# A change to a kernel

A Trainium2 kernel in raw Bass. Each change is traced through the code before it is run; then its result is given, and at the end why.

## The inputs

From the reference program:

~~~python
D_MODEL = 1024
BATCH = 1
SEQ = 256
DEPTH = 2
CHUNK = 64
N_BRANCH = 3
POOL_GROUPS = 4
POOL_GW = 128
POOL_W = POOL_GROUPS * POOL_GW
POOL_WINDOWS = (2, 4, 8, 16)
ML_HEADS = 4
ML_DH = 128
ML_W = ML_HEADS * ML_DH
CONV_W = 4
FOX_HEADS = 8
FOX_DH = 64
FOX_W = FOX_HEADS * FOX_DH
Q_BLOCK = 128
D_FF = 2816
N_EXPERTS = 8
TOP_K = 2
D_FF_EXPERT = 3584
MOE_BLOCK = 128
NORM_EPS = 1e-6
IN_SIZES = (POOL_W, ML_W, ML_W, ML_W, ML_W, ML_HEADS, ML_HEADS, FOX_W, FOX_W, FOX_W, FOX_HEADS, N_BRANCH * D_MODEL)
IN_W = sum(IN_SIZES)
N_DENSE = (DEPTH + 1) // 2
N_MOE = DEPTH // 2
DEPTH_2 = 1
HEAD_DIM = 64
RWKV_HEADS = 6
RWKV_W = RWKV_HEADS * HEAD_DIM
D_DECAY_LORA = 64
D_AAA_LORA = 64
D_GATE_LORA = 128
RWKV_SPLITS = (RWKV_W, RWKV_W, RWKV_W, D_DECAY_LORA, D_AAA_LORA, D_GATE_LORA)
RWKV_COLS = sum(RWKV_SPLITS)
GN_EPS = 64e-5
NSA_Q_HEADS = 6
NSA_KV_GROUPS = 2
NSA_Q_PER_KV = NSA_Q_HEADS // NSA_KV_GROUPS
NSA_W = NSA_Q_HEADS * HEAD_DIM
NSA_N_BRANCH = 3
CMP_LEN = 32
def setup_inputs(seed=0):
    out = dict(first_inputs(seed))
    for name, value in second_inputs(seed + 1).items():
        if name != "x":
            out[name + "_2"] = value
    return out
def setup_inputs(seed=0):
    import zlib
    import numpy as np
    out = dict(_drawn_inputs(seed))
    spreads = {}
    factors = {'ml_b_i': 64.0,
     'post_mix_norm_2': 3.577,
     'pre_ffn_norm_2': 3.566,
     'post_ffn_norm_2': 18.462,
     'rw_k_k_2': 27.071,
     'rw_k_a_2': 4.239,
     'rw_gn_w_2': 4.492,
     'rw_gn_b_2': 5.612,
     'cmp_pe_k_2': 64.0,
     'cmp_pe_v_2': 8.0,
     's5_lam_re_2': 64.0,
     's5_lam_im_2': 26.096,
     's5_log_dt_2': 27.136,
     's5_b_re_2': 37.088,
     's5_b_im_2': 36.808,
     's5_c_re_2': 35.6,
     's5_c_im_2': 36.2,
     'conv_b_2': 3.63,
     'ple_norm_2': 35.787}
    for name, (base, spread) in spreads.items():
        noise = np.random.default_rng([zlib.crc32(name.encode()), seed]).standard_normal(out[name].shape)
        drawn = base * np.exp(spread * noise) if base else spread * noise
        out[name] = __import__('jax').numpy.asarray(drawn.astype(out[name].dtype))
    for name, factor in factors.items():
        out[name] = (out[name] * factor).astype(out[name].dtype)
    return out
~~~

## The kernel

This version passes the check below. Parts that the changes do not touch are left out, as marked.

~~~python
from contextlib import ExitStack
import numpy as np
import concourse.bass as bass
from concourse import mybir
F32 = mybir.dt.float32
I32 = mybir.dt.int32
ALU = mybir.AluOpType
ACT = mybir.ActivationFunctionType
AX = mybir.AxisListType
P = 128
T = 256
TT = T // P
D = 1024
KD = D // P
SLOTS = 7
# ... lines 16 to 21 left out
FOX_HEADS, FOX_DH = 8, 64
# ... lines 23 to 26 left out
RW_HEADS, HD, RW_W = 6, 64, 384
C2_WL, C2_GL, C2_Q, C2_KC, C2_KW, C2_G, C2_S5 = 1152, 1280, 1408, 1792, 2304, 2560, 2578
N_IN2 = 2834
CHUNK = 64
GN_EPS = 64e-5
NSA_HEADS = 6
# ... lines 33 to 36 left out
class Signal:
    def __init__(self, sem):
        self.sem, self.n = sem, 0
    def on(self, ins, by=1):
        ins.then_inc(self.sem, by)
        self.n += by
        return ins
# ... lines 44 to 46 left out
    def step(self, ins, signal=None):
        s = signal or self.own
        s.on(ins)
        self.e.wait_ge(s.sem, s.n)
    def wait(self, signal, n):
        self.e.wait_ge(signal.sem, n)
class Machine:
    def __init__(self, nc, a, ctx):
        self.nc, self.a, self.ctx = nc, a, ctx
        self.names = {}
        self.slots = SLOTS - 1
        sem = lambda name: ctx.enter_context(nc.semaphore(name))
# ... lines 59 to 64 stand in the diff
        self.dirty = [0, 0]
        self.plan, self.slot_of, self.load_no, self.last_use = [], [], [], []
# ... lines 67 to 74 left out
        self.bank = [ctx.enter_context(nc.psum_tensor(f"bank{i}", [P, 512], F32)) for i in range(8)]
# ... lines 76 to 80 left out
    def signals(self, n):
        got = self.pools[self.turn][self.taken:self.taken + n]
        self.taken += n
        assert len(got) == n, "more semaphores than a pool has"
        return [Signal(s) for s in got]
    def sem(self):
        return self.signals(1)[0].sem
# ... lines 88 to 131 left out
        ins = pe.matmul(out, lhsT, rhs, start=start, stop=stop, **kw)
# ... lines 133 to 229 left out
    m.xT = m.sb("xT", [P, KD, T])
# ... lines 231 to 239 left out
    m.eps = m.sb("eps", [P, 2])
# ... lines 241 to 246 left out
    m.at = {}
# ... lines 248 to 252 left out
        for t, table in enumerate(PARAM_ROWS):
# ... lines 254 to 341 left out
    for name, at, k in PARAM_ROWS[t]:
# ... lines 343 to 367 left out
def par(m, name, at=0, j=0, n=1):
    t, r = m.at[(name, at)]
    return m.param[:, t, r + j:r + j + n]
# ... lines 371 to 375 left out
        sq_ready, sum_ready, root_ready, wide_ready, spread, vchain = m.signals(6)
# ... lines 377 to 462 left out
        xg = m.ring[:, SLOTS - 1, 1024:1024 + KD * T].rearrange("p (k n) -> p k n", k=KD)
        rstd, wide = m.sb("norm_rstd", [P, T // 4], ctx=ctx), m.sb("norm_wide", [P, T], ctx=ctx)
        r = m.sb("norm_r", [P, T], ctx=ctx)
        sq_ready, xg_ready, sum_ready, root_ready, wide_ready, spread, r_ready, pair_ready, pair_out, vchain = m.signals(10)
# ... lines 467 to 564 left out
        bank = m.bank[6 + i % 2]
# ... lines 566 to 593 left out
        bank = self.m.bank[6 + i % 2]
# ... lines 595 to 660 left out
        one = m.sb(f"gate_one_{l}", [8, T], ctx=ctx)
# ... lines 662 to 910 left out
def attention(m, name, ctx, heads, put, fill=None, early=None):
    nc = m.nc
    n = len(heads)
    S = m.sb(f"S_{name}", [P, 2, 384], ctx=ctx)
    X = m.sb(f"X_{name}", [P, 2, 384], ctx=ctx)
# ... lines 916 to 918 left out
    sc_ready, vchain, s_ready, max_ready, x_ready, p_ready, pt_ready, pt_out, o_ready, o_out = m.signals(10)
# ... lines 920 to 1056 left out
    br_ready, sig_ready, br_out, ml_out, vchain, tile_done, pair_ready = m.signals(7)
# ... lines 1058 to 1173 left out
def gated_ffn(m, name, norm, l, keys, act_tile, act_tile_v, tail, extra_bufs, post=None, extra=None):
    nc = m.nc
    nf = D_FF // P
    pair_ready, sig_ready, act_ready, down_done, y_ready, vchain, achain = m.signals(7)
    sq_ready, xg_ready, x_ready, sum_ready, root_ready, wide_ready, spread, r_ready, scaled, h_ready = m.signals(10)
    with ExitStack() as ctx:
        xg = m.sb(f"{name}_xg", [P, KD, T], ctx=ctx)
# ... lines 1181 to 1187 left out
        with nc.Block() as block:
            @block.tensor
            def _(pe):
                slab = lambda which, f: m.slab(pe, (keys[which], f // 4 * 512))
                def down(f):
                    pe.wait_ge(act_ready.sem, f + 1)
                    w = slab(2, f)
                    for c in range(KD):
                        m.mm(pe, m.bank[4 + c // 2][:, (c % 2) * T:(c % 2 + 1) * T], w[:, f % 4, c * P:(c + 1) * P],
                             act[:, f % 4, :], f == 0 and c % 2 == 0, f == nf - 1, down_done if c == KD - 1 else None,
                             skip_group_check=True)
# ... lines 1199 to 1203 left out
                for f in range(nf):
# ... lines 1205 to 1208 left out
                    for h in range(2):
                        w = slab(h, f)
                        for k in range(KD):
                            if f == 0 and h == 0:
                                pe.wait_ge(xg_ready.sem, k + 1)
# ... lines 1214 to 1218 left out
                        if f == 0 and h == 0:
                            pe.wait_ge(sq_ready.sem, KD)
# ... lines 1221 to 1229 left out
            def _(act_e):
                k = Engine(act_e, achain.sem)
                root = lambda n: act_e.activation(rstd[:], m.bank[7][:, 0:T // 4], ACT.Sqrt, scale=1.0 / D,
                                                  bias=m.eps[:, 0:1]).then_inc(root_ready.sem, 1)
                if post:
                    root(0)
# ... lines 1236 to 1241 stand in the diff
                act_e.wait_ge(spread.sem, 2 if post else 1)
                act_e.activation(r[:], m.bank[6][:, 0:T], ACT.Copy).then_inc(r_ready.sem, 1)
                for f in range(nf):
                    act_tile(act_e, k, f, raw[:, f, :] if f < RAW_BLOCKS else m.bank[f % 4], gate[:, f % 2, :], bufs, sg)
            @block.vector
            def _(v):
                k = Engine(v, vchain.sem)
                def root(n):
# ... lines 1250 to 1252 left out
                if post:
                    root(1)
                    v.wait_ge(spread.sem, 1)
                for c in range(KD):
                    if post:
# ... lines 1258 to 1264 stand in the diff
                for f in range(nf):
                    if f >= 4:
# ... lines 1267 to 1274 left out
                    if f == 0:
                        for c in range(KD):
                            v.tensor_tensor(m.hT[:, c, :], xg[:, c, :], r[:], ALU.mult).then_inc(h_ready.sem, 1)
# ... lines 1278 to 1358 left out
        self.picked = spare[:, 2 * D:2 * D + GRP * T].rearrange("p (g n) -> p g n", g=GRP)
# ... lines 1360 to 1369 left out
        self.both = sb("both", [P, TT, 2, 8])
# ... lines 1371 to 1389 left out
class Prepared:
# ... lines 1391 to 1408 left out
        self.masks_done, self.step_size, self.turn_in, self.sines, self.gchain, self.vchain = self.m.signals(6)
# ... lines 1410 to 1423 left out
        k.step(g.affine_select(out=self.up, in_=self.up, compare_op=ALU.is_gt, fill=0.0, base=0,
                               pattern=[[1, P]], channel_multiplier=-1))
        k.step(g.affine_select(out=self.upi, in_=self.upi, compare_op=ALU.is_ge, fill=0.0, base=0,
                               pattern=[[1, P]], channel_multiplier=-1))
        k.step(g.affine_select(out=self.low, in_=self.low, compare_op=ALU.is_gt, fill=0.0, base=0,
                               pattern=[[-1, P]], channel_multiplier=1))
# ... lines 1430 to 1450 left out
    def scalar(self, act, part):
# ... lines 1452 to 1459 left out
        else:
            act.wait_ge(self.turn_in.sem, 1)
            act.activation(MAG, T1, ACT.Exp).then_inc(self.sines.sem, 1)
            act.activation(ABI, T0, ACT.Sin).then_inc(self.sines.sem, 1)
            act.activation(ABR, T3, ACT.Sin).then_inc(self.sines.sem, 1)
    def vector(self, v, part):
        m, NT, Bn, Bf, Cn, fib = self.m, self.NT, self.Bn, self.Bf, self.Cn, self.fib
        DT, MAG, TH, ABR, ABI, FR, FI, T0, T1, T2, T3, LR, LI = (self.pr[:, i, :] for i in range(13))
        k = Engine(v, self.vchain.sem)
# ... lines 1469 to 1519 left out
class Routes:
# ... lines 1521 to 1527 left out
    def start(self):
        self.vchain, self.gchain, self.consts, self.mask_ready, self.pos_ready, self.e_ready, self.top_ready, self.h_out, \
            self.first_sel, self.diag_ready, self.rb_ready, self.rb_out = self.m.signals(12)
def experts(m, x, prep, router, rt):
    nc = m.nc
    G, U, DN = m.bank[0:3], m.bank[3:6], m.bank[6:8]
    SC = [m.bank[i] for i in range(4)]
    chunk = lambda ap, cg, nb: ap.rearrange("p (b c r) -> p c b r", c=4, r=32)[:, cg]
# ... lines 1536 to 1543 stand in the diff
    a = m.a
    def count(eng):
        eng.wait_ge(steps_ready.sem, 1)
        return eng.value_load(x.steps[0:1, 3 * N_STEPS:3 * N_STEPS + 1], min_val=1, max_val=N_STEPS)
    half = GRP * 2
    with nc.Block() as block:
        @block.tensor
        def _(pe):
            def locate(e):
                pe.wait_ge(token_ready.sem, 1)
# ... lines 1554 to 1565 left out
            def expand(key, e, w, banks, ready, q0=0, q1=KD // 2):
                nb = waves(e)[w][1]
                for q in range(q0, q1):
                    s = m.slab(pe, (key, e, w, q))
                    for kk in range(2):
                        k = 2 * q + kk
                        for g in range(GRP):
                            for cg in range(4):
                                end = k == KD - 1 and g == GRP - 1 and cg == 3
                                m.mm(pe, banks[g][32 * cg:32 * cg + 32, 0:32 * nb], x.he[:, e % 2, g, k, :],
                                     chunk(s[:, kk, :], cg, nb), k == 0, k == KD - 1, ready if end else None,
                                     skip_group_check=True)
                    m.done_with_slab()
            def contract(e, w):
                nb = waves(e)[w][1]
                for b in range(nb):
                    s = m.slab(pe, ("ed", e, w, b // 4))
                    for g in range(GRP):
                        for cg in range(4):
                            first, last = w == 0 and b == 0, w == 1 and b == nb - 1
                            end = last and g == GRP - 1 and cg == 3
                            m.mm(pe, DN[g // 2][32 * cg:32 * cg + 32, (g % 2) * T:(g % 2 + 1) * T], x.actT[w][:, g, b, :],
                                 s[:, b % 4, cg * T:(cg + 1) * T], first and g % 2 == 0, last, d_done if end else None,
                                 skip_group_check=True)
                    if b % 4 == 3 or b == nb - 1:
                        m.done_with_slab()
            def bring():
                pe.wait_ge(weighed.sem, 2)
# ... lines 1594 to 1983 left out
class Second:
# ... lines 1985 to 2006 left out
        self.at, n = {}, 0
# ... lines 2008 to 2021 left out
    def project(self):
        m, at, slot = self.m, self.at, self.slot
# ... lines 2024 to 2026 left out
        xg1, xg, sq1, sq2 = slot(5, 0, KD, T), self.gates[:, 0:KD, :], mixT, rw[:, 0:KD, :]
# ... lines 2028 to 2038 left out
        with ExitStack() as ctx:
# ... lines 2040 to 2052 left out
            with m.nc.Block() as block:
# ... lines 2054 to 2254 left out
                def _(v):
# ... lines 2256 to 2315 left out
                    v.wait_ge(s_ready.sem, 1)
# ... lines 2317 to 2342 left out
                    v.wait_ge(o_ready.sem, 1)
# ... lines 2344 to 2346 left out
                def _(g_):
                    c = Engine(g_, gchain.sem)
# ... lines 2349 to 2370 left out
                    for x in range(2):
                        name = ("cmp_pe_k_2", "cmp_pe_v_2")[x]
                        for gr in range(2):
                            for e in range(2):
                                rows_ = slice(64 * e, 64 * e + 64)
# ... lines 2376 to 2393 left out
    def attend(self):
        m, slot = self.m, self.slot
        rw, av, t3, q, kv, vtok, gb, mixT = self.rw, self.av, self.t3, self.q, self.kv, self.vtok, self.gb, self.mixT
        self.rho, self.kappa, vch = rw[:, 0:3, :], rw[:, 3:6, :], rw[:, 6:9, :]
        self.beta, self.alpha = av, t3
        bonus = mixT[:, 0:3, :]
        LT, X, XT, PP = (slot(2, 768 * i, 12, CHUNK) for i in range(4))
        self.XT, self.LT, self.X, self.PP = XT, LT, X, PP
        self.KT, self.QB, self.QK = slot(2, 3072, 12, CHUNK), slot(4, 0, 12, CHUNK), slot(4, 768, 12, CHUNK)
        LM = [slot(3, 2048 + 768 * i, 12, CHUNK) for i in range(2)]
        Sc, Xs, PT = (slot(4, 1536 + 768 * i, 2, 384) for i in range(3))
        self.bt, self.kt = slot(5, 2304, TT, RW_W), slot(5, 3072, TT, RW_W)
        self.table = slot(6, 0, 2, self.NT, T)
        self.wglu = m.hT[:, 4:8, :].rearrange("p (k a) n -> p k (a n)", k=2)
        n_heads = 2 * NSA_HEADS
        LEVELS = 5
        sb = lambda name, *shape: m.sb(f"sec_{name}", [P, *shape], ctx=self.ctx)[:]
        self.vt = sb("v_tok", TT, RW_W)
        with ExitStack() as ctx:
            sb = lambda name, *shape: m.sb(f"sec_{name}", [P, *shape], ctx=ctx)[:]
            ob, rounds = sb("branches", NSA_HEADS, T), slot(3, 3584, 2, T)
# ... lines 2415 to 2421 stand in the diff
            out_of = lambda b, rows_, w: m.bank[b][rows_, 0:384].rearrange("p (b w) -> p b w", w=w)
            R2 = (slice(0, 64), slice(64, 128))
            turns = [(src, dst, t) for src, dst in ((self.beta, self.bt), (self.kappa, self.kt)) for t in range(TT)]
            with m.nc.Block() as block:
                @block.tensor
                def _(pe):
                    def products(keys, queries, bank0):
                        for p in range(3):
                            for t in range(TT):
                                for c in range(2):
                                    tok = slice(t * P + c * CHUNK, t * P + (c + 1) * CHUNK)
# ... lines 2433 to 2437 left out
                    def scores(i):
                        h, br = i % NSA_HEADS, i // NSA_HEADS
                        hp = R2[h % 2]
                        key = 2 + br + (0 if h // 3 == h % 2 else 4)
                        if i >= 2:
                            pe.wait_ge(s_ready.sem, i - 1)
# ... lines 2444 to 2447 left out
                    def turn(i):
                        pe.wait_ge(sm_ready.sem, i + 1)
                        if i:
                            pe.wait_ge(pt_out.sem, i)
# ... lines 2452 to 2454 left out
                    def values(i):
# ... lines 2456 to 2458 left out
                        pe.wait_ge(pt_out.sem, i + 1)
                        if i >= 2:
                            pe.wait_ge(o_out.sem, i // 2)
                        pe.matmul(o[:, 0:T], v[:, 0, :], PT[:, i % 2, 0:T], start=True, stop=True)
                        o_ready.on(pe.matmul(o[:, P:T], v[:, 1, :], PT[:, i % 2, T:384], start=False, stop=True,
                                             skip_group_check=True))
# ... lines 2465 to 2469 left out
                    def late_round(n):
# ... lines 2471 to 2479 left out
                        elif n <= 5:
                            if n == 5:
                                pe.wait_ge(late_out.sem, 5)
                            else:
                                pe.wait_ge(late_in.sem, 1)
# ... lines 2485 to 2514 left out
                    for n in range(1, LEVELS + 2):
# ... lines 2516 to 2522 left out
                        else:
                            pe.wait_ge(xt_out.sem, 2 * LEVELS)
# ... lines 2525 to 2554 left out
                def _(v):
# ... lines 2556 to 2569 left out
                    def divide(i):
                        b = i % 2
                        v.wait_ge(e_ready.sem, 2 * (i + 1))
# ... lines 2573 to 2575 left out
                    def late_shift(u):
                        x, mu = (vch[:, u - 1, :], 5 + u) if u else (rw[:, 2, :], 2)
                        v.wait_ge(late_out.sem, u + 1)
# ... lines 2579 to 2593 left out
                    for n in range(1, LEVELS + 2):
# ... lines 2595 to 2614 left out
                        v.wait_ge(o_ready.sem, 2 * n)
# ... lines 2616 to 2621 left out
                    v.wait_ge(late_out.sem, 6)
                    v.tensor_tensor(self.sw, vch, bonus, ALU.mult)
                @block.scalar
                def _(act):
                    def powers(i):
                        b = i % 2
                        act.wait_ge(max_ready.sem, i + 1)
                        if i >= 2:
                            act.wait_ge(pt_ready.sem, i - 1)
                        e_ready.on(act.activation(Xs[:, b, 0:P], Sc[:, b, 0:P], ACT.Exp, bias=mx[:, b, 0:1], accum_out=sm[:, b, 0:1]))
                        e_ready.on(act.activation(Xs[:, b, P:384], Sc[:, b, P:384], ACT.Exp, bias=mx[:, b, 1:2], accum_out=sm[:, b, 1:2]))
                    def turn_out(i):
                        act.wait_ge(pt_ready.sem, i + 1)
                        if i >= 2:
                            act.wait_ge(o_ready.sem, i - 1)
                        pt_out.on(act.activation(PT[:, i % 2, :], m.bank[2][:, 0:384], ACT.Copy))
                    def late_copy(u, bank):
                        act.wait_ge(late_ready.sem, u + 1)
                        if u >= 2:
                            act.wait_ge(late_in.sem, u - 1)
                        late_out.on(act.activation(late[:, u % 2, 1:], m.bank[bank][:, 0:T], ACT.Copy))
                    for i, (src, dst, t) in enumerate(turns):
                        act.wait_ge(turned.sem, i + 1)
                        turned_out.on(act.activation(dst[:, t, :], m.bank[4 + i % 4][:, 0:RW_W], ACT.Copy,
                                                     scale=-1.0 if src is self.beta else 1.0))
# ... lines 2647 to 2650 left out
                    for n in range(1, LEVELS + 2):
# ... lines 2652 to 2663 left out
                        if n == 4:
                            act.wait_ge(late_ready.sem, 5)
                            act.activation(self.us[:, 0, :], m.bank[6][:, 0:T], ACT.Copy)
                            act.activation(bonus[:, 0:2, :], m.bank[7][:].rearrange("p (a n) -> p a n", a=2), ACT.Copy)
                            late_out.on(act.activation(bonus[:, 2, :], m.bank[6][:, T:2 * T], ACT.Copy))
# ... lines 2669 to 2674 stand in the diff
                @block.gpsimd
                def _(g):
                    k = Engine(g, gchain.sem)
                    k.step(g.memset(PP, 0.0))
                    g.wait_ge(mat_out.sem, 2)
                    def angles(j):
                        part, c = j // 4, 2 * (j % 4)
                        x = self.table[:, part, c:c + 2, :]
                        for t in range(2):
                            k.step(g.tensor_scalar(x[:, t, :], self.tcol, self.TURN[:, c + t:c + t + 1], (0.0, 0.25)[part],
# ... lines 2685 to 2691 stand in the diff
                            angles(2 * n - 5)
                            g.wait_ge(p_ready.sem, n - 2)
# ... lines 2694 to 2696 left out
                    for j in range(NSA_HEADS):
                        p = j % 3
                        g.wait_ge(o_out.sem, j + 1)
# ... lines 2700 to 2704 left out
    def scan(self):
        m, slot, NT, table, us, mixT = self.m, self.slot, self.NT, self.table, self.us, self.mixT
        alpha, rho, vt, bt, kt, KT, QB, QK, XT, dc = (self.alpha, self.rho, self.vt, self.bt, self.kt, self.KT, self.QB, self.QK,
                                                      self.XT, self.dc)
        flat_ = lambda x: x.rearrange("p a n -> p (a n)")
        O = flat_(self.X).rearrange("p (a n) -> p a n", a=3)
        sq = flat_(self.LT).rearrange("p (a n) -> p a n", a=3)
        R = flat_(self.PP).rearrange("p (t n) -> p t n", t=TT)
        U = slot(3, 3584, RW_W)
# ... lines 2714 to 2718 left out
        post = [[post[:, b, i, :].rearrange("p (a n) -> p a n", a=2) for i in range(2)] for b in range(2)]
        n_chunks = T // CHUNK
# ... lines 2721 to 2732 stand in the diff
            with m.nc.Block() as block:
                @block.tensor
                def _(pe):
# ... lines 2736 to 2742 stand in the diff
                        pe.wait_ge(state_ready.sem, c + 1)
                        for h, p, hp, hc in heads:
                            ins = pe.matmul(m.bank[h % 2][rows_, p * 64:(p + 1) * 64], alpha[hp, p, tok], S[hp, p, :],
                                            start=True, stop=True)
# ... lines 2747 to 2774 stand in the diff
                        if t >= 2:
                            pe.wait_ge(bu_used.sem, t - 1)
                        for i in range(2):
                            ins = pe.matmul(m.bank[4 + t % 2][:, i * T:(i + 1) * T], self.BT[i][r, t // 4, :], us[r, t // 4, :],
                                            start=True, stop=True)
                        bu_ready.on(ins)
# ... lines 2781 to 2786 stand in the diff
                        pe.matmul(o, self.CT[2][:, t // 4, c], B[:, 1, :], start=False, stop=False)
                        pe.matmul(o, self.CT[1][:, t // 4, c], B[:, 0, :], start=False, stop=False)
                        y_ready.on(pe.matmul(o, self.CT[1][:, t // 4, c], A[:, 1, :], start=False, stop=True))
                    def out(q, k0, k1):
                        w = m.slab(pe, ("2", "out", q // 4))
                        for k in range(k0, k1):
                            ins = m.mm(pe, m.bank[q // 2][:, q % 2 * T:(q % 2 + 1) * T], w[:, k, q % 4 * P:(q % 4 + 1) * P],
# ... lines 2794 to 2814 stand in the diff
                            mean_ready.on(ins)
                        if t == n_chunks + 2:
                            pe.wait_ge(root.sem, 1)
                            for q in range(KD):
# ... lines 2819 to 2825 stand in the diff
                            pe.wait_ge(sq_ready.sem, 1)
                            for p in range(3):
# ... lines 2828 to 2833 stand in the diff
                        for k in range(2):
# ... lines 2835 to 2840 stand in the diff
                    for q in range(KD):
                        out(q, 6, 8)
# ... lines 2843 to 2846 left out
                    m.settle(pe, out_ready)
                    pe.wait_ge(osum_ready.sem, osum_ready.n)
                @block.vector
                def _(v):
                    k = Engine(v, vchain.sem)
                    def pre(t):
# ... lines 2853 to 2859 stand in the diff
                        bu_used.on(v.tensor_tensor(M[b][1], x, wide(table[:, 0, t, :]), ALU.mult))
                    def scans(t):
# ... lines 2862 to 2868 left out
                        if t >= 2:
                            v.wait_ge(y_ready.sem, t - 1)
# ... lines 2871 to 2903 stand in the diff
                                                             scalar=-1.0 / HD, in1=O[:, p, :], op0=ALU.mult, op1=ALU.add)
                            k.step(ins, d_ready)
                        if t == n_chunks + 1:
                            v.wait_ge(root.sem, 1)
                            k.step(v.reciprocal(sq, sq))
                            k.step(v.tensor_tensor(O, O, sq, ALU.mult))
                        if t == n_chunks + 2:
                            for p in range(3):
                                ins = v.tensor_scalar(O[:, p, :], O[:, p, :], par(m, "rw_gn_w_2", 0, p), par(m, "rw_gn_b_2", 0, p),
# ... lines 2913 to 2927 left out
                def _(g):
                    def sum_up(t):
# ... lines 2930 to 2932 left out
                        sums.on(g.tensor_tensor(M[b][0][:, 1, :], M[b][0][:, 1, :], M[b][1][:, 0, :], ALU.subtract))
                    sum_up(0)
                    for t in range(NT):
# ... lines 2936 to 2941 left out
                        pb.on(g.tensor_tensor(post[b][1], z[:, b], wide(table[:, 0, t, :]), ALU.mult))
                @block.scalar
# ... lines 2944 to 2962 stand in the diff
                    for p in range(3):
                        ins = act.activation(sq[:, p, :], m.bank[2 + p // 2][:, (p % 2) * T:(p % 2 + 1) * T], ACT.Sqrt,
                                             scale=1.0 / HD, bias=m.eps[:, 1:2])
                    root.on(ins)
                    act.wait_ge(y_in.sem, 1)
# ... lines 2968 to 2973 stand in the diff
                                                    ACT.Square))
                @block.sync
# ... lines 2976 to 2980 left out
def matrix_of(h, t):
    return (h % 2) * 6 + (h // 2) * 2 + t
TWO_PI = 2.0 * float(np.pi)
ROUND = 1.5 * 2.0 ** 23
PI_INSIDE = 3.1415925
# ... lines 2986 to 2994 left out
        k.step(v.scalar_tensor_tensor(out=x, in0=t, scalar=-part, in1=x, op0=ALU.mult, op1=ALU.add))
# ... lines 2996 to 3000 left out
def last_norms(m):
# ... lines 3002 to 3004 left out
    with ExitStack() as ctx:
# ... lines 3006 to 3008 left out
        p_turned, pT_in, e_ready, e_out, sq_ready, sum_ready, root_ready, wide_ready, spread, x_ready, gate_ready, sig_ready, \
            e_done, out_ready, turned, copied, stored, vchain, achain = m.signals(19)
        with nc.Block() as block:
            @block.tensor
            def _(pe):
# ... lines 3014 to 3030 left out
                def turn(n):
                    pe.wait_ge(out_ready.sem, ORDER.index(n) + 1)
# ... lines 3033 to 3041 left out
                pe.wait_ge(sq_ready.sem, 1)
# ... lines 3043 to 3050 left out
                for k in range(4):
# ... lines 3052 to 3054 left out
                    if k == 2:
                        pe.wait_ge(sq_ready.sem, 2)
# ... lines 3057 to 3071 left out
            def _(act):
                act.activation(sq[:], m.hT[:], ACT.Square).then_inc(sq_ready.sem, 1)
                act.wait_ge(p_turned.sem, 1)
                act.activation(pT[:], m.bank[5][:].rearrange("p (k n) -> p k n", k=2), ACT.Copy).then_inc(pT_in.sem, 1)
# ... lines 3076 to 3164 left out
~~~

## The check

Each version is built for the chip and then run in the instruction-level simulator with its race detector on. The run must end, and the outputs must be finite and agree with the reference within bounds. A version can fail by a data race, a semaphore race, a deadlock, NaN or inf, wrong values, a read of memory that it has not written, or a refusal by the build. The simulator fills memory that was never written with NaN and refuses most reads of bytes that still belong to an earlier tile. The race detector takes semaphore waits and drains, with what follows from them, as order. Queue order serves between TensorE's matmuls and transposes, except in the row-tile case below; on another engine it does not order a compute instruction's write after an earlier compute instruction's read, whatever the distance. It also counts as data races, when nothing orders them, two engines on one PSUM bank and 32-partition quadrant, reads included; two matmuls from different row tiles of one tiling mode into one bank and quadrant; and two Pool instructions in which different Q7 cores both read or both write the same 16 partitions, the cores being counted from each operand's start partition. A wait on an engine's compute instruction covers its earlier compute instructions. Most reads of SBUF or PSUM bytes last written under another tensor's name are refused, padding included.

## Change 1, to the kernel above

~~~diff
--- before.py
+++ after.py
@@ -59,6 +59,7 @@
         self.slab_in = [sem(f"slab_in{i}") for i in range(SLOTS)]
         self.slabs_used = sem("slabs_used")
         self.load_in = [sem(f"load_in{i}") for i in range(9)]
+        self.fetch = [sem(f"fetch{i}") for i in range(2)]
         self.pools = [[sem(f"phase{b}_{i}") for i in range(58)] for b in (0, 1)]
         self.turn = 0
         self.taken = 0
@@ -1236,6 +1237,7 @@
                 for c in range(KD):
                     if post:
                         act_e.wait_ge(x_ready.sem, c + 1)
+                        act_e.activation(xg[:, c, :], m.xT[:, c, :], ACT.Copy, scale=par(m, norm, l, c)).then_inc(xg_ready.sem, 1)
                     act_e.activation(m.hT[:, c, :], m.xT[:, c, :], ACT.Square).then_inc(sq_ready.sem, 1)
                 act_e.wait_ge(sum_ready.sem, 1)
                 root(1)
@@ -1258,7 +1260,8 @@
                         k.step(v.scalar_tensor_tensor(out=raw[:, 0, 0:T], in0=m.hT[:, c, :], scalar=par(m, post, 0, c),
                                                       in1=m.bank[6][:, 0:T], op0=ALU.mult, op1=ALU.mult))
                         k.step(v.tensor_tensor(m.xT[:, c, :], m.xT[:, c, :], raw[:, 0, 0:T], ALU.add), x_ready)
-                    v.tensor_scalar(xg[:, c, :], m.xT[:, c, :], par(m, norm, l, c), None, ALU.mult).then_inc(xg_ready.sem, 1)
+                    else:
+                        v.tensor_scalar(xg[:, c, :], m.xT[:, c, :], par(m, norm, l, c), None, ALU.mult).then_inc(xg_ready.sem, 1)
                 root(2 if post else 1)
                 v.wait_ge(r_ready.sem, 1)
                 v.wait_ge(xg_ready.sem, KD)
@@ -1536,8 +1539,9 @@
     gath, he_ready, g_ready, sg_ready, u_ready, mul_done, at_ready, d_done, ye_ready, sc_ready, added, sel_ready, selT_ready, \
         rows_ready, rows_out, sp_ready, sp_out, vchain = m.signals(18)
     w_in, some_ready, pair_ready, sig_ready, hid_ready, down_done, step_added, steps_ready = m.signals(8)
-    picked, index_ready, token_ready, pchain = m.signals(4)
-    written, zero_ready, zero_in, pairs_ready, brought, weighed = m.signals(6)
+    index_ready, token_ready, pchain = m.signals(3)
+    picked, brought = (Signal(x) for x in m.fetch)
+    written, zero_ready, zero_in, pairs_ready, weighed = m.signals(5)
     prep.start()
     rt.start()
     wg, wu = (buf[:].rearrange("p a b -> p (a b)")[:, 0:D].rearrange("p (k n) -> p k n", k=KD) for buf in (x.sg, x.act))
@@ -2415,7 +2419,7 @@
             mx, sm = sb("max", 2, 2), sb("sum", 2, 2)
             late = self.late
             mat_ready, mat_out, turned, turned_out, lm_ready, x_in, p_ready, pp_out, dx_ready, dxt_ready, x_out, xt_out, \
-                sc_ready, s_ready, max_ready, e_ready, sm_ready, pt_ready, pt_out, o_ready, o_out, vchain, gchain, late_ready, late_out, late_in = m.signals(26)
+                sc_ready, s_ready, max_ready, e_ready, sm_ready, pt_ready, pt_out, o_ready, o_out, vchain, gchain, late_ready, late_out, late_in, angled = m.signals(27)
             b12 = lambda b: m.bank[b][:, 0:384].rearrange("p (a n) -> p a n", a=6)
             first = lambda x, w: x.rearrange("p a n -> p (a n)").rearrange("p (b u w) -> p b u w", u=2, w=w)[:, :, 0, :]
             second = lambda x, w: x.rearrange("p a n -> p (a n)").rearrange("p (b u w) -> p b u w", u=2, w=w)[:, :, 1, :]
@@ -2669,6 +2673,10 @@
                         if n == 5:
                             act.wait_ge(late_ready.sem, 6)
                             late_out.on(act.activation(self.us[:, 1, :], m.bank[6][:, 0:T], ACT.Copy))
+                            act.wait_ge(angled.sem, 1)
+                        if n >= LEVELS:
+                            x = self.table[:, :, n - LEVELS, :]
+                            act.activation(x, x, ACT.Sin, scale=2.0 * PI_INSIDE)
                     for t in range(TT):
                         act.wait_ge(turned.sem, len(turns) + t + 1)
                         act.activation(self.vt[:, t, :], m.bank[6 + t][:, 0:RW_W], ACT.Copy)
@@ -2685,7 +2693,7 @@
                                                    ALU.mult, ALU.add))
                         k.step(g.tensor_scalar(rounds, x, 1.0, ROUND, ALU.mult, ALU.add))
                         k.step(g.tensor_scalar(rounds, rounds, -ROUND, None, ALU.add))
-                        k.step(g.tensor_tensor(x, x, rounds, ALU.subtract))
+                        k.step(g.tensor_tensor(x, x, rounds, ALU.subtract), angled if j == 4 else None)
                     for n in range(1, LEVELS + 1):
                         if n > 2:
                             angles(2 * n - 6)
@@ -2721,12 +2729,13 @@
         with ExitStack() as ctx:
             S = m.sb("sec_state", [P, 3, HD], ctx=ctx)
             Sn = m.sb("sec_state_new", [P, 3, HD], ctx=ctx)
-            kv_ready, kv_out, state_ready, r_ready, r_out, u_ready, u_out, ds_ready, o_ready, o_in, o_out, mean_ready, d_ready, \
-                sq_ready, var_ready, root, r_done, mix_done, out_ready = m.signals(19)
+            kv_ready, kv_out, state_ready, r_ready, r_out, u_ready, u_out, ds_ready, o_ready, o_in, mean_ready, d_ready, \
+                sq_ready, var_ready, root, r_done, mix_done, out_ready, past_ready = m.signals(19)
             bu_ready, bu_used, sin, sums, z_ready, pa, pb, y_ready, y_in, gelu, glu_ready, sg_ready, vchain = m.signals(13)
             osq_ready, osum_ready = m.signals(2)
             osq = slot(5, 0, KD, T)
             R2 = (slice(0, 64), slice(64, 128))
+            KB = (0, 1, 2, 6)
             b192 = lambda b: m.bank[b][:, 0:192].rearrange("p (a n) -> p a n", a=3)
             heads = [(h, h // 2, R2[h % 2], slice(h * 64, (h + 1) * 64)) for h in range(RW_HEADS)]
             wide = lambda x: x.rearrange("p (a n) -> p a n", a=1).broadcast_to([P, 2, T])
@@ -2736,7 +2745,7 @@
                     def keyed(c):
                         t, rows_ = c // 2, R2[c % 2]
                         for h, p, hp, hc in heads:
-                            ins = pe.matmul(m.bank[c][rows_, hc], KT[rows_, matrix_of(h, t), :], vt[rows_, t, hc], start=True, stop=True)
+                            ins = pe.matmul(m.bank[KB[c]][rows_, hc], KT[rows_, matrix_of(h, t), :], vt[rows_, t, hc], start=True, stop=True)
                         kv_ready.on(ins)
                     def old(c):
                         rows_, tok = R2[c % 2], slice(c * CHUNK, (c + 1) * CHUNK)
@@ -2747,28 +2756,35 @@
                         r_ready.on(ins)
                     def solve(c):
                         t, rows_, tok = c // 2, R2[c % 2], slice(c * CHUNK, (c + 1) * CHUNK)
-                        pe.wait_ge(r_out.sem, c + 1)
-                        if c:
-                            pe.wait_ge(o_in.sem, c)
+                        if c == 0:
+                            pe.wait_ge(kv_out.sem, 1)
+                        else:
+                            pe.wait_ge(r_out.sem, c)
                         for h, p, hp, hc in heads:
                             ins = pe.matmul(m.bank[3][rows_, hc], XT[rows_, matrix_of(h, t), :], R[rows_, t, hc], start=True, stop=True)
                         u_ready.on(ins)
                         if c:
-                            pe.wait_ge(o_out.sem, c)
-                        for h, p, hp, hc in heads:
-                            pe.matmul(m.bank[2 + 5 * (h % 2)][hp, p * 64:(p + 1) * 64], S[hp, p, :], rho[hp, p, tok], start=True, stop=True)
+                            pe.wait_ge(o_in.sem, c)
+                            for h, p, hp, hc in heads:
+                                ins = pe.matmul(m.bank[2 + 5 * (h % 2)][hp, p * 64:(p + 1) * 64], S[hp, p, :], rho[hp, p, tok],
+                                                start=p == 0, stop=False, skip_group_check=True)
+                            past_ready.on(ins)
                     def new(c):
                         t, rows_ = c // 2, R2[c % 2]
                         pe.wait_ge(u_out.sem, c + 1)
+                        if c == 0:
+                            pe.wait_ge(kv_out.sem, 3)
                         for h, p, hp, hc in heads:
                             o = m.bank[0][hp, p * 64:(p + 1) * 64]
                             pe.matmul(o, bt[rows_, t, hc], U[rows_, hc], start=True, stop=False)
                             ins = pe.matmul(o, kt[rows_, t, hc], vt[rows_, t, hc], start=False, stop=True)
                         ds_ready.on(ins)
                         for h, p, hp, hc in heads:
-                            o, i = m.bank[3][hp, p * 64:(p + 1) * 64], matrix_of(h, t)
-                            pe.matmul(o, U[rows_, hc], QB[rows_, i, :], start=True, stop=False)
-                            ins = pe.matmul(o, vt[rows_, t, hc], QK[rows_, i, :], start=False, stop=True)
+                            if c and h == 0:
+                                pe.wait_ge(past_ready.sem, c)
+                            o, i = m.bank[2 + 5 * (h % 2)][hp, p * 64:(p + 1) * 64], matrix_of(h, t)
+                            pe.matmul(o, U[rows_, hc], QB[rows_, i, :], start=c == 0 and p == 0, stop=False, skip_group_check=True)
+                            ins = pe.matmul(o, vt[rows_, t, hc], QK[rows_, i, :], start=False, stop=True, skip_group_check=True)
                         o_ready.on(ins)
                     def bu(t):
                         r = slice(32 * (t % 4), 32 * (t % 4) + 32)
@@ -2781,6 +2797,8 @@
                     def y(t):
                         pe.wait_ge(pa.sem, t + 1)
                         pe.wait_ge(pb.sem, t + 1)
+                        if t == 0:
+                            pe.wait_ge(kv_out.sem, n_chunks)
                         c = slice(32 * (t % 4), 32 * (t % 4) + 32)
                         o, A, B = m.bank[6][c, t // 4 * T:(t // 4 + 1) * T], post[t % 2][0], post[t % 2][1]
                         pe.matmul(o, self.CT[0][:, t // 4, c], A[:, 0, :], start=True, stop=False)
@@ -2794,21 +2812,24 @@
                                        mixT[:, k, :], k == 3 and q % 2 == 0, k == KD - 1, out_ready if k == KD - 1 else None,
                                        skip_group_check=True)
                     bu(0)
+                    keyed(0)
+                    keyed(1)
+                    solve(0)
+                    keyed(2)
+                    keyed(3)
                     bu(1)
-                    for c in range(n_chunks):
-                        keyed(c)
-                    pe.wait_ge(kv_out.sem, n_chunks)
-                    old(0)
                     for t in range(NT):
                         if t < n_chunks:
-                            solve(t)
+                            if t:
+                                solve(t)
                             new(t)
                         if t + 2 < NT:
                             bu(t + 2)
                         if t + 1 < n_chunks:
                             old(t + 1)
                         if t == n_chunks - 1:
-                            pe.wait_ge(o_out.sem, n_chunks)
+                            pe.wait_ge(o_in.sem, n_chunks)
+                            pe.wait_ge(state_ready.sem, n_chunks + 1)
                             for p in range(3):
                                 ins = pe.matmul(m.bank[p // 2][:, (p % 2) * T:(p % 2 + 1) * T], m.pair_ones[:], O[:, p, :],
                                                 start=True, stop=True)
@@ -2819,7 +2840,7 @@
                                 out(q, 3, 6)
                         if t == n_chunks + 3:
                             pe.wait_ge(r_done.sem, 1)
-                            for q in range(KD):
+                            for q in range(2):
                                 out(q, 0, 3)
                         y(t)
                         if t == n_chunks:
@@ -2828,6 +2849,8 @@
                                 ins = pe.matmul(m.bank[2 + p // 2][:, (p % 2) * T:(p % 2 + 1) * T], m.pair_ones[:], sq[:, p, :],
                                                 start=True, stop=True)
                             var_ready.on(ins)
+                    for q in range(2, KD - 2):
+                        out(q, 0, 3)
                     pe.wait_ge(m.load_in[3], 32)
                     pe.wait_ge(gelu.sem, 1)
                     for n in range(4):
@@ -2835,6 +2858,8 @@
                             ins = pe.matmul(m.bank[4 + n // 2][:, (n % 2) * T:(n % 2 + 1) * T], self.wglu[:, k, n * P:(n + 1) * P],
                                             us[:, k, :], start=(k == 0), stop=(k == 1))
                     glu_ready.on(ins)
+                    for q in range(KD - 2, KD):
+                        out(q, 0, 3)
                     for _ in range(4):
                         m.done_with_slab()
                     pe.wait_ge(mix_done.sem, 1)
@@ -2853,7 +2878,8 @@
                         b = t % 2
                         x = m.bank[4 + b][:].rearrange("p (a n) -> p a n", a=2)
                         v.wait_ge(bu_ready.sem, t + 1)
-                        v.wait_ge(sin.sem, t + 1)
+                        if t >= 2:
+                            v.wait_ge(sin.sem, t - 1)
                         if t >= 2:
                             v.wait_ge(sums.sem, t - 1)
                         v.tensor_tensor(M[b][0], x, wide(table[:, 1, t, :]), ALU.mult)
@@ -2871,33 +2897,28 @@
                         pa.on(v.tensor_tensor(post[b][0], z[:, b], wide(table[:, 1, t, :]), ALU.mult))
                     def right(c):
                         rows_, t = R2[c % 2], c // 2
-                        v.wait_ge(r_ready.sem, c + 1)
+                        v.wait_ge(r_ready.sem, c)
                         v.wait_ge(kv_out.sem, c + 1)
                         x = R[rows_, t, :].rearrange("p (a b n) -> p b a n", b=2, n=64)
                         for h in range(2):
                             ins = v.tensor_tensor(x[:, h], x[:, h], b192(h)[rows_], ALU.add)
                         k.step(ins, r_out)
                     def state(c):
-                        tok = slice(c * CHUNK, (c + 1) * CHUNK)
                         v.wait_ge(ds_ready.sem, c + 1)
                         k.step(v.tensor_tensor(Sn[:], b192(0), S[:], ALU.add))
                         k.step(v.tensor_tensor(S[:], Sn[:], dc[:, :, c:c + 1].broadcast_to([P, 3, HD]), ALU.mult), state_ready)
-                        v.wait_ge(o_in.sem, c + 1)
-                        for h in range(2):
-                            ins = v.tensor_tensor(O[R2[h], :, tok], O[R2[h], :, tok], b192(2 + 5 * h)[R2[h]], ALU.add)
-                        o_out.on(ins)
                     k.step(v.memset(S[:], 0.0), state_ready)
                     pre(0)
                     for t in range(NT):
                         if t + 1 < NT:
                             pre(t + 1)
-                        if t < n_chunks:
+                        if 1 <= t < n_chunks:
                             right(t)
                         scans(t)
                         if t < n_chunks:
                             state(t)
                         if t == n_chunks:
-                            v.wait_ge(o_out.sem, n_chunks)
+                            v.wait_ge(o_in.sem, n_chunks)
                             v.wait_ge(mean_ready.sem, 1)
                             for p in range(3):
                                 ins = v.scalar_tensor_tensor(out=O[:, p, :], in0=m.bank[p // 2][:, (p % 2) * T:(p % 2 + 1) * T],
@@ -2944,19 +2965,24 @@
                 def _(act):
                     def sine(t):
                         sin.on(act.activation(table[:, :, t, :], table[:, :, t, :], ACT.Sin, scale=2.0 * PI_INSIDE))
-                    sine(0)
+                    def keyed_out(c):
+                        act.wait_ge(kv_ready.sem, c + 1)
+                        kv_out.on(act.activation(R[R2[c % 2], c // 2, :], m.bank[KB[c]][R2[c % 2], 0:RW_W], ACT.Copy))
+                    keyed_out(0)
+                    keyed_out(1)
                     for c in range(n_chunks):
-                        act.wait_ge(kv_ready.sem, c + 1)
-                        kv_out.on(act.activation(R[R2[c % 2], c // 2, :], m.bank[c][R2[c % 2], 0:RW_W], ACT.Copy))
-                    sine(1)
-                    for c in range(n_chunks):
+                        act.wait_ge(u_ready.sem, c + 1)
+                        u_out.on(act.activation(U[R2[c % 2], :], m.bank[3][R2[c % 2], 0:RW_W], ACT.Copy))
+                        if c == 0:
+                            keyed_out(2)
+                            keyed_out(3)
+                        act.wait_ge(o_ready.sem, c + 1)
+                        for h in range(2):
+                            ins = act.activation(O[R2[h], :, c * CHUNK:(c + 1) * CHUNK], b192(2 + 5 * h)[R2[h]], ACT.Copy)
+                        o_in.on(ins)
                         if c < 3:
                             sine(2 * c + 2)
                             sine(2 * c + 3)
-                        act.wait_ge(u_ready.sem, c + 1)
-                        u_out.on(act.activation(U[R2[c % 2], :], m.bank[3][R2[c % 2], 0:RW_W], ACT.Copy))
-                        act.wait_ge(o_ready.sem, c + 1)
-                        o_in.on(act.activation(O[:, :, c * CHUNK:(c + 1) * CHUNK], b192(3), ACT.Copy))
                     act.wait_ge(d_ready.sem, 1)
                     act.activation(sq, O, ACT.Square).then_inc(sq_ready.sem, 1)
                     act.wait_ge(var_ready.sem, 1)
@@ -2968,6 +2994,7 @@
                     act.activation(us, gl, ACT.Gelu_apprx_tanh).then_inc(gelu.sem, 1)
                     act.wait_ge(glu_ready.sem, 1)
                     act.activation(gl, m.bank[5][:].rearrange("p (a n) -> p a n", a=2), ACT.Sigmoid).then_inc(sg_ready.sem, 1)
+                    act.activation(Sn[:, 0, 0:1], m.eps[:, 0:1], ACT.Sqrt)
                     for b in range(4):
                         act.wait_ge(out_ready.sem, 2 * b + 2)
                         osq_ready.on(act.activation(osq[:, 2 * b:2 * b + 2, :], m.bank[b][:].rearrange("p (a n) -> p a n", a=2),
~~~

### Trace

1. Hunks in order.
- Machine: two new semaphores, `fetch`.
- gated_ffn scalar: for `post`, ACT writes `xg[:, c, :]` and increments `xg_ready`. Vector: its own `xg` write moves under `else`.
- experts: `picked` and `brought` use `m.fetch`; signals go from 4 and 6 to 3 and 5.
- attend: new `angled`. ACT applies Sin in place to `table[:, :, 0, :]` and `[:, :, 1, :]`; Pool signals at `j == 4`.
- scan: `o_out` goes, `past_ready` comes, and `KB = (0, 1, 2, 6)`. Chunk 0 skips `old` and `right`. Past and new output terms accumulate in banks 2 and 7. ACT copies O directly, the sines are reordered, `out(q, 0, 3)` is split, and a dummy Sqrt writes `Sn`.

2. Counts. Experts falls from 18+8+4+6 = 36 to 18+8+3+5 = 34 pool signals. Scan's first group swaps one name for another and stays at 19. Attend takes 27; its pool's other takers are partly left out. The named semaphores are 7+1+9+2+116 = 135, under the 256 on the core, of which some are reserved. `Signal(x)` starts at n = 0, and with DEPTH 2 there is one MoE layer, so its count matches a fresh semaphore.

3. gated_ffn. Can ACT read `m.xT[:, c, :]` too early? It follows `act_e.wait_ge(x_ready.sem, c + 1)`, and `x_ready` sits on the add into xT. `par(...)` is a [P,1] scale, legal on ACT. With `post` only ACT increments `xg_ready`, otherwise only Vector, so eight increments come from one engine. PE waits k + 1 and Vector waits KD. ACT's Square then overwrites hT chunk c, whose Vector reader was stepped before the add. No hole there.

4. attend. `angles(j)` covers part j//4 and columns 2*(j%4) and the next. Columns 0 and 1 come from j = 0 (part 0) and j = 4 (part 1). The Pool loop gives n=3: 0 and 1; n=4: 2 and 3; n=5: 4 and 5. So `angled` reaches 1 after both, each earlier Pool step having been waited on. ACT waits at n = 5, then transforms index 0; at n = 6 index 1. Later angles touch other columns. Could the wait close a cycle? Pool's j = 4 comes before its n = 5 `p_ready` wait of 3 and after the n = 4 wait of 2, which belongs to earlier levels. The rest of Pool's level body is left out; nothing printed closes a cycle.

5. Sine counts in scan. ACT now makes six: t = 2..7. `pre(t)` waits `sin` t - 1: t=2 needs 1, t=4 needs 3, t=7 needs 6. Indices 0 and 1 were finished in the preceding block. Pool reads the table for `pb` through left-out waits; the printed side shows Vector feeding it z after `pre` and `scans`.

6. Start of scan. PE: bu(0); keyed(0) to bank 0 rows 0-63; keyed(1) to bank 1 rows 64-127; solve(0) waits `kv_out` 1 and writes bank 3 rows 0-63; keyed(2) to bank 2 rows 0-63; keyed(3) to bank 6 rows 64-127. ACT: copies 0 and 1, U after `u_ready` 1, copies 2 and 3, then waits `o_ready` 1. PE new(0) needs `u_out` 1 and `kv_out` 3, both ahead of ACT's `o_ready` wait. No circle. With S zero, R for chunk 0 is the keyed product alone, so dropping old(0) keeps the value.

7. Counts for later chunks. old(1) brings `r_ready` to 1, right(1) waits 1 and sets `r_out` 1, solve(1) waits `r_out` 1. The last: old(3) gives 3, right(3) waits 3, solve(3) waits 3. `state_ready` is 1 after the memset and c+2 after state(c); old(c) waits c+1. Vector t=1 runs pre(2), needing `sin` 1, made after o_in(0), which needs only new(0).

8. Do the merged accumulations lose a term? For c ≥ 1 the past loop starts with h=0 in bank 2 rows 0-63, `start=p == 0`, clearing that bank's bits there; h=1 does so for bank 7 rows 64-127. Heads with p=1 and p=2 find clear bits and overwrite. All new matmuls use start False and add where bits are set. For c=0, the U matmul of p=0 clears, p=1 overwrites, and each QK matmul adds. The Trainium skill's PSUM page states that one start per bank and quadrant with disjoint columns works this way. The sum equals the old two-part addition.

9. Row tiles. The past term uses row tile `hp`; the new term uses `rows_`. At c=1, bank 2 rows 0-63 take row tile 0 from past and row tile 64 from new. Queue order would not serve. `pe.wait_ge(past_ready.sem, c)` at h=0 orders them; `past_ready` is on the last head, covering earlier ones. At c=2 bank 7 sees tile 64 then tile 0, with the same wait. new(c-1) to past(c) is ordered by `o_in` c. Bank 0: old(c) uses tile 0, new(c) tile c%2, joined by right and `r_out`; new(c) to old(c+1) goes through `state_ready`.

10. Bank sharing between engines. keyed(2) in bank 2 is evacuated under `kv_out` 3 before new(0). Bank 6 is read by ACT for chunk 3, and y(0) writes after `kv_out` 4. Old(1) on bank 1 follows `kv_out` 3. Mean matmuls write banks 0 and 1 after `state_ready` 5, covering Vector's last bank 0 read, and after `o_in` 4 for O. Variance in banks 2 and 3 comes after `sq_ready`, which follows ACT's last O and U reads.

11. S, U and O hazards. S is rewritten after `ds_ready` c+1, and past(c) was issued before that matmul on PE, so the wait covers it. U rows are reused two chunks later, after `o_ready`. O is written only by ACT until `d_ready`; Vector waits `o_in` 4 and `mean_ready`. Operand shapes agree: [64, 3, 64] on both sides.

12. Tail. `out(q, 0, 3)` runs q = 0,1 at t = 7, q = 2..5 after the loop, q = 6,7 after the GLU: all eight once. Each bank's start was at k = 3 with even q, ahead of these. GLU uses banks 4 and 5, apart from 0..3. The dummy Sqrt writes `Sn`: ACT has waited `d_ready`, a Vector instruction after state(3)'s stepped reads, so that write is ordered; eps column 0 is initialised and a [P,1] operand is legal.

13. The riskiest new access is the mixed-row-tile accumulation in banks 2 and 7, closed by `pe.wait_ge(past_ready.sem, c)` and `pe.wait_ge(o_in.sem, c)`. Remaining doubt lies in left-out Pool waits and pool totals. The forecast is that the version passes.

Verdict before the run: it passes the check (chance of passing: 84 in 100).

### Result

The version passed the check. It also gave the right result on a Trainium2 chip.

## Why change 1 passed

A near version failed with a data race:

~~~text
PsumBankConflict: PSUM bank conflict (core 0): PE WRITE(bank2) and the earlier PE WRITE(bank2) both use PSUM bank 2, partitions 0-31, and nothing orders them: the earlier instruction is PE instruction #8994 and engine PE is only synchronized with PE instructions through #8989. PSUM collision: two Tensor Engine matmuls from different row tiles (stationary operands at SBUF partitions 0 and 64, tiling mode 64x64) write the same PSUM bank quadrant (partitions 0-63 and 0-63) without ordering. The PE array runs different row tiles of one tiling mode concurrently; on trn2 this is NRT error 1004 (PSUM_COLLISION) at 4 or more fp32 columns per matmul and silently wrong sums at 1-2 columns.
[cut]
~~~

From that version to this one (the hunks that bear on the fault; one other is left out):

~~~diff
--- before.py
+++ after.py
@@ -2731,5 +2731,5 @@
             Sn = m.sb("sec_state_new", [P, 3, HD], ctx=ctx)
             kv_ready, kv_out, state_ready, r_ready, r_out, u_ready, u_out, ds_ready, o_ready, o_in, mean_ready, d_ready, \
-                sq_ready, var_ready, root, r_done, mix_done, out_ready = m.signals(18)
+                sq_ready, var_ready, root, r_done, mix_done, out_ready, past_ready = m.signals(19)
             bu_ready, bu_used, sin, sums, z_ready, pa, pb, y_ready, y_in, gelu, glu_ready, sg_ready, vchain = m.signals(13)
             osq_ready, osum_ready = m.signals(2)
@@ -2767,6 +2767,7 @@
                             pe.wait_ge(o_in.sem, c)
                             for h, p, hp, hc in heads:
-                                pe.matmul(m.bank[2 + 5 * (h % 2)][hp, p * 64:(p + 1) * 64], S[hp, p, :], rho[hp, p, tok], start=True,
-                                          stop=False, skip_group_check=True)
+                                ins = pe.matmul(m.bank[2 + 5 * (h % 2)][hp, p * 64:(p + 1) * 64], S[hp, p, :], rho[hp, p, tok],
+                                                start=p == 0, stop=False, skip_group_check=True)
+                            past_ready.on(ins)
                     def new(c):
                         t, rows_ = c // 2, R2[c % 2]
@@ -2780,6 +2781,8 @@
                         ds_ready.on(ins)
                         for h, p, hp, hc in heads:
+                            if c and h == 0:
+                                pe.wait_ge(past_ready.sem, c)
                             o, i = m.bank[2 + 5 * (h % 2)][hp, p * 64:(p + 1) * 64], matrix_of(h, t)
-                            pe.matmul(o, U[rows_, hc], QB[rows_, i, :], start=c == 0, stop=False, skip_group_check=True)
+                            pe.matmul(o, U[rows_, hc], QB[rows_, i, :], start=c == 0 and p == 0, stop=False, skip_group_check=True)
                             ins = pe.matmul(o, vt[rows_, t, hc], QK[rows_, i, :], start=False, stop=True, skip_group_check=True)
                         o_ready.on(ins)
~~~

The place most easily broken is the merged output sum in banks 2 and 7. For each c from 1 on, the past term has stationary `S[hp, p, :]` and the new term has `U[rows_, hc]` or `vt[rows_, t, hc]`. At c = 1, bank 2 partitions 0-63 are written from row tile 0 by the past term and from row tile 64 by the new term; at c = 2, bank 7 meets tile 64 and then tile 0.

The line `pe.wait_ge(past_ready.sem, c)` at `h == 0` orders them, since `past_ready.on(ins)` sits on the last past matmul. `pe.wait_ge(o_in.sem, c)` orders the previous chunk's new matmuls and ACT's read before the next past term.

The near version lacked `past_ready` and its wait. Its message names two PE writes of bank 2 with stationary operands at partitions 0 and 64, unordered; the pair is likely past(1) and new(1). The deciding rule comes from the message and the Trainium skill's PSUM page: different row tiles of one tiling mode may not write one bank and quadrant without ordering.

The sum itself keeps its value because `start=p == 0` clears each bank's quadrants once and later heads use disjoint columns, as the same page allows. The near version also had `start=True` on every past head; what that did to the values is not run.

The trace in hindsight. The forecast was right. Step 9 decided it: it set tile 0 against tile 64 in bank 2 at c = 1, the swap in bank 7 at c = 2, and closed both with `past_ready`. Step 8 settled the start flags. The recounts hold: 36 to 34 signals in `experts`, 135 named semaphores, `sin` 1, 3 and 6, and `angled` after both j = 0 and j = 4. Steps 2, 4 and 5 leaned in part on left-out pool takers and Pool lines; the pass settles those doubts for the build and the race detector.

To carry over. When two matmul groups are merged to accumulate in one PSUM bank, compare the start partitions of their stationary operands for each chunk parity, and look for a wait or an explicit drain wherever the row tile changes within a bank and quadrant in one tiling mode. Check too that, where groups are open together in a bank and quadrant, start is set once, on the first matmul there.
